# A change to a kernel

A Trainium2 kernel in Tile. Each change is traced through the code before it is run; then its result is given, and at the end why.

## The inputs

From the reference program:

~~~python
D_MODEL = 1024
BATCH = 1
SEQ = 2048
DEPTH = 1
HEAD_DIM = 64
N_ATTN_HEADS = 12
ATTN_WIDTH = N_ATTN_HEADS * HEAD_DIM
N_FOURIER_GROUPS = 4
FOURIER_GROUP_DIM = 64
FOURIER_WIDTH = N_FOURIER_GROUPS * FOURIER_GROUP_DIM
MIX_WIDTH = ATTN_WIDTH + FOURIER_WIDTH
IN_PROJ_WIDTH = 3 * ATTN_WIDTH + FOURIER_WIDTH
DILATED_PATTERNS = ((128, 1), (512, 4), (2048, 16))
N_REL_BUCKETS = 32
REL_MAX_DISTANCE = 1024
D_FF = 2816
CONV_WIDTH = 3
EPS = 1e-6
NEG_INF = -1e30
kernel_name = "hymba_dilated_fnet_convglu_block"
_first_inputs = setup_inputs
_narrow_inputs = setup_inputs
~~~

The reference program's inputs, by name, type and shape:

~~~text
x: float32 [1, 2048, 1024]
norm_mix_gain: float32 [1, 1024]
w_in: float32 [1, 1024, 2560]
attn_out_gain: float32 [1, 768]
rel_bias_table: float32 [32, 12]
fourier_w: float32 [1, 4, 64, 64]
fourier_b: float32 [1, 4, 64]
fourier_out_gain: float32 [1, 256]
w_out: float32 [1, 1024, 1024]
norm_ffn_gain: float32 [1, 1024]
w_gate: float32 [1, 1024, 2816]
w_val: float32 [1, 1024, 2816]
conv_w: float32 [1, 3, 2816]
conv_b: float32 [1, 2816]
w_down: float32 [1, 2816, 1024]
final_norm_gain: float32 [1024]
~~~

## The kernel

This version passes the check below. Parts that the changes do not touch are left out, as marked.

~~~python
import math
from contextlib import ExitStack
import numpy as np
import concourse.bass as bass
import concourse.tile as tile
import concourse.bass_isa as bass_isa
from concourse import mybir
F32 = mybir.dt.float32
F16 = mybir.dt.float16
BF16 = mybir.dt.bfloat16
I32 = mybir.dt.int32
AF = mybir.ActivationFunctionType
OP = mybir.AluOpType
AX = mybir.AxisListType.X
PSUM = bass.MemoryType.PSUM
DRAM = bass.MemoryType.DRAM
S = 2048
D = 1024
NH = 12
HD = 64
NP = NH // 2
KT = D // 128
AW = NH * HD
FW = 256
DFF = 2816
NF = DFF // 128
NK = NF // 2
EPS = 1e-6
# ... lines 29 to 34 stand in the diff
R_MIX, R_ATT, R_FOU, R_FFN, R_CW, R_CB = 0, 8, 14, 16, 24, 24 + 3 * NF
N_ROWS = R_CB + NF
def _shape_constants():
    import jax.numpy as jnp
    nb, max_exact, far = 16, 8, 1024
    hot = np.zeros((32, 3 * 384), np.float32)
    mask = np.zeros((1, 3 * 384), np.float32)
    rel0 = np.arange(384) - 191
    for b, (_, d) in enumerate(BRANCHES):
# ... lines 44 to 60 left out
    hi = tw.astype(np.float16)
    lo = (tw - hi.astype(np.float64)).astype(np.float16)
# ... lines 63 to 76 left out
def sub(ap, off, dims):
    return bass.AP(tensor=ap.tensor, offset=ap.offset + off, ap=dims)
# ... lines 79 to 81 left out
        self.st = block.wst.tile([128, KT, 256], F32, name="wst_v")
# ... lines 83 to 92 left out
        self.s, self.inv = self.b.pow2(self.m, 13, self.tag, reduced=True)
# ... lines 94 to 102 left out
        self.s, self.inv = self.b.pow2(self.b.root(self.m), 13, self.tag, reduced=True)
        return self
    def scale(self, s=None):
        self.b.nc.vector.tensor_scalar(self.st, self.st, self.s[:, 0:1] if s is None else s, None, op0=OP.mult)
    def split(self, w, c0=0):
        nc, k0 = self.b.nc, 0
        for x, eng in zip(w, (nc.vector, nc.gpsimd) if len(w) > 1 else (nc.gpsimd,)):
            src = self.st[:, k0:k0 + x.shape[2], c0:c0 + x.shape[3]]
            nc.scalar.activation(x[:, 0], src, AF.Copy)
            eng.tensor_tensor(x[:, 1], src, x[:, 0], op=OP.subtract)
            k0 += x.shape[2]
        return w, self.inv
def halves(w):
    return [w[:, :, :4], w[:, :, 4:]]
class Block:
    def __init__(self, tc, io, dbg=None, pairs=NP, stop=None):
        self.tc, self.nc, self.io = tc, tc.nc, io
        self.dbg = dbg or {}
        self.pairs = pairs
        self.stop = stop
        self.v_inv = {}
    def all_max(self, amax, name, n=1):
        t = self.small.tile([128, n], F32, name=name + "_a")
        self.nc.gpsimd.partition_all_reduce(t, amax, 128, bass_isa.ReduceOp.absmax)
        return t
    def pow2(self, amax, up, name, n=1, reduced=False):
        nc, sm = self.nc, self.small
        t = amax if reduced else self.all_max(amax, name, n)
        nc.vector.tensor_scalar(t, t, 2.0 ** -90, 2.0 ** 90, op0=OP.max, op1=OP.min)
        p = sm.tile([128, n], F32, name=name + "_p")
        nc.vector.tensor_scalar(p.bitcast(I32), t.bitcast(I32), 0x7F800000, None, op0=OP.bitwise_and)
        s = sm.tile([128, n], F32, name=name + "_s")
        nc.vector.tensor_scalar(s.bitcast(I32), p.bitcast(I32), -1, (254 + up) << 23, op0=OP.mult, op1=OP.add)
        inv = sm.tile([128, n], F32, name=name + "_i")
        nc.vector.tensor_scalar(inv, p, 2.0 ** -up, None, op0=OP.mult)
        return s, inv
# ... lines 139 to 143 left out
    def split(self, hi, lo, src, scale):
        nc = self.nc
        nc.scalar.activation(hi, src, AF.Copy, scale=scale)
        nc.vector.scalar_tensor_tensor(lo, src, scale, hi, op0=OP.mult, op1=OP.subtract)
    def split_w(self, hi, lo, src, scale):
        nc = self.nc
        nc.vector.tensor_scalar(src, src, scale, None, op0=OP.mult)
        nc.scalar.activation(hi, src, AF.Copy)
        nc.gpsimd.tensor_tensor(lo, src, hi, op=OP.subtract)
    def rstd(self, ss, dim, name, unit2=None, width=None):
        nc, sm = self.nc, self.small
        n = ss.shape[-1]
        new = lambda x: sm.tile([128, width or n], F32, name=name + x)[:, :n]
        v = new("_v")
        if unit2 is None:
            nc.vector.tensor_scalar(v, ss, 1.0 / dim, EPS, op0=OP.mult, op1=OP.add)
        else:
            nc.vector.tensor_scalar(v, ss, unit2, 1.0 / dim, op0=OP.mult, op1=OP.mult)
            nc.vector.tensor_scalar(v, v, EPS, None, op0=OP.add)
        y = new("_y")
        nc.scalar.activation(y, v, AF.Sqrt)
        r = new("_r")
        nc.vector.reciprocal(r, y)
        t = new("_t")
        nc.vector.tensor_tensor(t, r, v, op=OP.mult)
        nc.vector.tensor_tensor(t, t, r, op=OP.mult)
        nc.vector.tensor_scalar(t, t, -0.5, 1.5, op0=OP.mult, op1=OP.add)
        nc.vector.tensor_tensor(r, r, t, op=OP.mult)
        return r
    def rsqrt(self, r, v, name):
        nc, sm = self.nc, self.small
        t = sm.tile([128, v.shape[-1]], F32, name=name + "_q")
        tt, ts = nc.vector.tensor_tensor, nc.vector.tensor_scalar
        ts(r.bitcast(I32), v.bitcast(I32), 1, None, op0=OP.arith_shift_right)
        ts(r.bitcast(I32), r.bitcast(I32), -1, 0x5F3759DF, op0=OP.mult, op1=OP.add)
        ts(v, v, -0.5, None, op0=OP.mult)
        for _ in range(3):
            tt(t, r, r, op=OP.mult)
            tt(t, t, v, op=OP.mult)
            nc.vector.scalar_tensor_tensor(r, t, 1.5, r, op0=OP.add, op1=OP.mult)
    def mm3(self, out, lh, ll, rh, rl, first, last):
        t = self.nc.tensor
        t.matmul(out, lh, rh, start=first, stop=False)
        t.matmul(out, lh, rl, start=False, stop=False)
        t.matmul(out, ll, rh, start=False, stop=last)
    def dma(self, dst, src, **kw):
        return self.nc.sync.dma_start(dst, src, **kw)
# ... lines 191 to 197 left out
    def run(self):
        tc, nc, io = self.tc, self.nc, self.io
        with ExitStack() as ctx:
            ec = ctx.enter_context
            self.const = ec(tc.tile_pool(name="const", bufs=1))
            self.dram = ec(tc.tile_pool(name="dram", bufs=1, space=DRAM))
            self.attn_d = self.dram.tile([S, AW], F32, name="attn_d")
            self.x2_d = self.dram.tile([S, D], F32, name="x2_d")
            self.wst = ec(self.pool("wst", 2))
            with ExitStack() as mid:
# ... lines 208 to 217 left out
                self.h2T = ec(self.pool("h2", 1)).tile([128, 2, KT, S], F16, name="h2T")
                self.out_proj()
                if self.stop == "x2":
                    nc.sync.dma_start(self.out_ap, self.x2_d)
                    return
                self.glu()
            with self.pool("smD", 3) as self.small:
                self.down()
    def pool(self, name, bufs, space=None, **kw):
        if space is None:
            return self.tc.tile_pool(name=name, bufs=bufs, reuse_waits="tile", **kw)
        return self.tc.tile_pool(name=name, bufs=bufs, space=space, reuse_waits="tile", **kw)
    def gains(self, first):
# ... lines 231 to 237 stand in the diff
            parts = ((R_ATT, 6, "attn_out_gain"), (R_FOU, 2, "fourier_out_gain"), (R_FFN, 8, "norm_ffn_gain"),
                     (R_CW, 3 * NF, "conv_w"), (R_CB, NF, "conv_b"))
        r0, r1 = parts[0][0], parts[-1][0] + parts[-1][1]
        nc.vector.memset(rows, 0.0)
        for r, n, key in parts:
            self.dma(rows[r:r + n], sub(io[key], 0, [[128, n], [1, 128]]))
        yield
# ... lines 245 to 269 stand in the diff
    def to_T(self, rows_of, dst, kt0, kts, gcol, mk, n_t0, n_t):
        nc = self.nc
        for k in range(kts):
            t = mk()
            for j in range(n_t):
                nc.tensor.transpose(t[:, j * 128:(j + 1) * 128], rows_of[j][:, k * 128:(k + 1) * 128], self.eye)
            sl = slice(n_t0 * 128, (n_t0 + n_t) * 128)
            self.split(dst[:, 0, kt0 + k, sl], dst[:, 1, kt0 + k, sl], t[:, :n_t * 128],
                       self.gs[:, gcol + k:gcol + k + 1])
    def mixer(self):
        tc, nc, io = self.tc, self.nc, self.io
        self.v_d = self.dram.tile([S, NP, 2 * VW], F16, name="v_d")
        self.qk, self.al, self.G = {}, {}, None
        self.acc_d = [None] + [self.dram.tile([NP, S, 2 * RW], F32, name=f"acc_d{b}") for b in (1, 2)]
        with ExitStack() as ctx:
# ... lines 285 to 289 left out
            pv = tc.alloc_tile_pool(name="pv", bufs=1, side="right", reuse_waits="tile")
# ... lines 291 to 309 left out
    def mmtile(self):
        return self.ps.tile([128, 512], F32, name="mm", bufs=self.mm_bufs)
# ... lines 312 to 330 left out
    def project(self, pv):
        nc, io, sm = self.nc, self.io, self.small
        xr = self.tc.alloc_tile_pool(name="xr", bufs=1, side="right", reuse_waits="tile")
        uT = self.uT = [self.fu.tile([128, 2, S], F16, name=f"uT{j}") for j in range(2)]
        rows, stat, W = {}, {}, {}
        def load(c, js=range(4), queue=nc.sync):
            for j in js:
                rows.setdefault(c, []).append(xr.tile([128, D], F32, name="x", bufs=4))
                queue.dma_start(rows[c][j], sub(io["x"], (4 * c + j) * 128 * D, [[D, 128], [1, D]]))
        def squares(c, js):
            if js[0] == 0:
                stat[c] = sm.tile([128, 4], F32, name="xss")
            for j in js:
                sq = xr.tile([128, D], BF16, name="sq")
                nc.scalar.activation(sq, rows[c][j], AF.Square, accum_out=stat[c][:, j:j + 1])
        def norm(c, js):
            r = self.rstd(stat[c][:, js[0]:js[-1] + 1], D, "xr", width=4)
            for i, j in enumerate(js):
                nc.vector.tensor_scalar(rows[c][j], rows[c][j], r[:, i:i + 1], None, op0=OP.mult)
        def turn(c, k):
            self.to_T([x[:, k * 128:(k + 1) * 128] for x in rows[c]], self.hT, k, 1, R_MIX + k, self.mmtile, 4 * c, 4)
        def half_turn(k, h):
            self.to_T([x[:, k * 128:(k + 1) * 128] for x in rows[0][2 * h:2 * h + 2]], self.hT, k, 1, R_MIX + k, self.mmtile,
                      2 * h, 2)
        def fourier_in(c, j):
            o, sl, js = self.mmtile(), slice(c * 512, (c + 1) * 512), slice(j * 128, (j + 1) * 128)
            w = W["f"]
            for k in range(KT):
# ... lines 359 to 370 stand in the diff
        self.eye = self.const.tile([128, 128], F32, name="eye")
        self.dma(self.eye, io["c_eye"])
        wv = self.staged("w_in", 2 * AW, "wv")
        load(0, (2, 3))
        wf = self.staged("w_in", 3 * AW, "wf")
        next(gains)
        w = pv.tile([128, 2, KT, 256], F16, name="w_v")
# ... lines 378 to 381 left out
        for k in range(KT):
# ... lines 383 to 396 left out
        self.mT = [self.qkp.tile([128, 2, S], F16, name=n, bufs=2) for n in ("Tq", "Kd")]
        hooks = {}
        def at(c, part, i, *fns):
            hooks.setdefault((c, part, i), []).extend(fns)
# ... lines 401 to 469 left out
        w, inv = wv
# ... lines 471 to 474 left out
        def products():
            if a == 0:
                self.v_r = pv.tile([128, 2, 4, VW], F16, name="vrow", bufs=2)
                nc.gpsimd.memset(self.v_r[:, :, :, HD:HD + 1], 1.0)
                nc.gpsimd.memset(self.v_r[:, :, :, VW - 1:VW], 0.0)
            keep.append((self.mmtile()[:, :256], self.v_r))
            tok = slice((2 * t2 + a) * 128, (2 * t2 + a + 1) * 128)
            for k in range(KT):
                x = w[k // 4][:, :, k % 4]
                self.mm3(keep[0][0], hT[:, 0, k, tok], hT[:, 1, k, tok], x[:, 0], x[:, 1], k == 0, k == KT - 1)
# ... lines 485 to 494 left out
        st = self.wst.tile([128, 2, KT, 128], F32, name="wst_v")
# ... lines 496 to 500 left out
            self.qk_m = self.small.tile([128, 2], F32, name="am_qk")
# ... lines 502 to 506 left out
        w, m = self.new_wqk(), self.small.tile([128, 2], F32, name="am_qk")
# ... lines 508 to 514 left out
        nc, st = self.nc, self.qk_w
        s, inv = self.pow2(self.qk_m, 13, "wqk", 2, reduced=True)
# ... lines 517 to 594 left out
    def plan(self, p):
        at = lambda n, fn: self.timers.setdefault(40 * p + n, []).append(fn)
# ... lines 597 to 611 left out
        for i, b in enumerate(self.order(p)):
            nxt = (p, self.order(p)[i + 1]) if i < 2 else (n, self.order(n)[0])
            if nxt[0] < self.pairs:
                at(g + 4, lambda nxt=nxt: self.v_blocks(*nxt))
            g += 8 if b == 2 else 16
        if p:
            for q4, load, mix in ((0, 4, 7), (1, 5, 10), (2, 11, 14), (3, 14, 17)):
# ... lines 619 to 633 stand in the diff
        if p == 0 and n < 3:
            return 1
        return 0 if n < 3 else 1 if n >= 32 else 2
    def attention(self, hT, i0):
        nc, tc = self.nc, self.tc
        self.timers, self.pipe, self.R0, self.Ro = {}, [], {}, {}
        self.G = 0
        for p in range(self.pairs):
            self.plan(p)
            fill = self.qk_units(p + 1) if p + 1 < self.pairs else self.fourier
            count = 0
            for b in self.order(p):
                for R, groups, fin in self.batches(p, b):
                    for tiles, h, t0, done in groups:
                        for fn in self.timers.pop(self.G, []):
                            fn()
                        us = [u for u in (next(fill, None) for _ in range(self.share(p, count))) if u]
                        self.step(self.group(p, h, b, tiles, R, t0), fin if done else None, us)
                        self.G += 1
                        count += 1
                        if p + 1 == self.pairs and count == 40:
                            i1 = len(nc.cur_bb.bb.instructions)
                        if p + 2 == self.pairs and count == 40:
# ... lines 657 to 663 stand in the diff
        for i in range(5):
            for fn in self.timers.pop(self.G, []):
                fn()
            n = -(-len(us) // (5 - i))
            self.step(None, None, us[:n])
            us = us[n:]
            self.G += 1
        for g in sorted(self.timers):
            for fn in self.timers[g]:
                fn()
        self.G = None
        self.in_order(i0, i1)
# ... lines 676 to 682 stand in the diff
                    m = 4 * q4 + 2 * g - 1
                    tiles = [(1, 0, m if m >= 0 else "edge"), (1, 0, m + 1)]
                    groups += [(tiles, h, 2 * g, g == 1 and h == 1) for h in range(2)]
                self.R0[p, q4] = R
                yield R, groups, None
        elif b == 1:
            for rho in range(4):
                R = at.tile([128, 4, 2, RW], F32, name="R", bufs=4)
# ... lines 691 to 694 left out
                yield R, groups, lambda R=R, rho=rho: self.rows_dma(R, self.acc_d[1], p * S * 2 * RW, 2 * RW, 4, rho,
                                                                    0, slice(0, 3), 3, out=True)
        else:
            for g in range(4):
                R = at.tile([128, 4, 2, RW], F32, name="R", bufs=4)
# ... lines 700 to 730 left out
    def mix(self, p, q4, eng, put):
        Rs = [self.R0.pop((p, q4))] + self.Ro.pop((p, q4))
        e = self.weigh(Rs)
        if put:
            self.after(1, lambda: self.mixed(p, q4, Rs, e, eng, put))
        else:
            self.mixed(p, q4, Rs, e, eng, put)
# ... lines 738 to 747 left out
    def rows_dma(self, R, dst, base, row, d, r, m0, full, edge, out=False, w=None):
        w = w or row
        L = S // d
        parts = [(slice(0, 128), full, [[d * row, 128], [128 * d * row, full.stop - full.start], [1, w]],
                  (64 + 128 * m0) * d + r)]
# ... lines 753 to 756 left out
        for pp, tt, dims, tok in parts:
# ... lines 758 to 765 left out
        nc, at, ps = self.nc, self.at, self.ps
# ... lines 767 to 769 left out
        hs = slice(h * 64, h * 64 + 64)
# ... lines 771 to 773 left out
        for (_, r, m) in tiles:
# ... lines 775 to 818 left out
        def sums():
            pT = keep["pT"]
            keep["av"] = []
            for j0 in range(0, len(plan), 2):
                av = ps.tile([128, 512], F32, name="av", bufs=2)
                keep["av"].append(av)
                for j in range(2):
                    o, wd, _, pieces = plan[j0 + j]
                    a = j * (HD + 1)
                    for (pp, _, _, blocks) in pieces:
                        for i, n in enumerate(blocks):
                            c = slice(o + i * 128 + pp.start, o + i * 128 + pp.stop)
                            d = av[pp, a:a + HD + 1]
                            self.mm3(d, pT[:, 0, c], pT[:, 1, c], vb[:, n, h, :HD + 1], vb[:, n, h, HD + 1:],
                                     i == 0, i == len(blocks) - 1)
# ... lines 834 to 843 left out
        nc, sm = self.nc, self.small
# ... lines 845 to 853 left out
    def merge(self, p, Rs, e, eng):
        nc, at, sm = self.nc, self.at, self.small
        V = [R.rearrange("p t h r -> p (t h) r") for R in Rs]
# ... lines 857 to 873 left out
        nc, io = self.nc, self.io
# ... lines 875 to 882 left out
        nc, io, sm = self.nc, self.io, self.small
        ch, wb = self.ch, self.wb
        cwf = xr.tile([128, D], BF16, name="sq").bitcast(F32).rearrange("p (a b n) -> p a b n", a=2, b=2)
# ... lines 886 to 904 left out
    def fourier(self, uT, pv, w1):
        nc, io, sm = self.nc, self.io, self.small
        fp = self.tc.alloc_tile_pool(name="fg", bufs=1, side="right", reuse_waits="tile")
# ... lines 908 to 916 left out
        G = fp.tile([128, 16, 256], F32, name="G")
        X = [G[:, r] for r in range(9)]
        Y = [None] + [G[:, 8 + r] for r in range(1, 8)]
        A, B, M = OP.add, OP.subtract, OP.mult
        tt, stt = nc.vector.tensor_tensor, nc.vector.scalar_tensor_tensor
        fb, tw = self.fb, self.tw
        R, zs, gs = RESIDUES, {}, {}
# ... lines 924 to 929 left out
        def parts(i):
            z = fp.tile([128, 2, 768], F16, name="z", bufs=2)
            self.split(z[:, 0, 256:], z[:, 1, 256:], zs[i], 2.0 ** -20)
            nc.vector.tensor_scalar(z[:, :, :256], z[:, :, 512:], -1.0, None, op0=M)
            zs[i] = z
# ... lines 935 to 961 left out
        w2, wo = {}, self.wo_steps
# ... lines 963 to 998 left out
        rows = self.rows16 = {}
# ... lines 1000 to 1025 left out
        for fn in todo:
            fn()
    def dft16(self, fp, X, Y):
        nc = self.nc
        tt = nc.vector.tensor_tensor
        stt = nc.vector.scalar_tensor_tensor
        ts = nc.vector.tensor_scalar
        A, B, M = OP.add, OP.subtract, OP.mult
# ... lines 1034 to 1037 left out
        rows = self.rows16
# ... lines 1039 to 1060 left out
        stt(C2, f, c, b, op0=M, op1=A)
        stt(b, f, -c, b, op0=M, op1=A)
        stt(S2, m, c, M2, op0=M, op1=A)
        stt(M2, m, c, M2, op0=M, op1=B)
# ... lines 1065 to 1071 left out
        stt(g, O2, c, O0, op0=M, op1=A)
        stt(O0, O2, -c, O0, op0=M, op1=A)
        ts(a, O1, k1, None, op0=M)
        stt(a, O3, k3, a, op0=M, op1=A)
# ... lines 1076 to 1083 left out
        stt(g, P2, c, Y4, op0=M, op1=A)
        stt(Y4, P2, c, Y4, op0=M, op1=B)
        ts(a, P1, k3, None, op0=M)
        stt(a, P3, k1, a, op0=M, op1=A)
# ... lines 1088 to 1098 left out
    def fourier_squares(self, fp, rows, e):
        self.fss = self.small.tile([128, 8], F32, name="fss")
        for i in range(8):
            sq = fp.tile([128, 256], BF16, name="sq")
            self.nc.scalar.activation(sq, rows[2 * i + e], AF.Square, accum_out=self.fss[:, i:i + 1])
    def fourier_norm(self):
        nc, ss = self.nc, self.fss
        nc.vector.tensor_scalar(ss, ss, self.kap[:, 2:3], 1.0 / FW, op0=OP.mult, op1=OP.mult)
        nc.vector.tensor_scalar(ss, ss, EPS, None, op0=OP.add)
        r = self.small.tile([128, 8], F32, name="frs")
        self.rsqrt(r, ss, "frs")
        nc.vector.tensor_scalar(r, r, self.kap[:, 0:1], None, op0=OP.mult)
        self.fss = r
    def fourier_scale(self, rows, e):
        for i in range(8):
            t = rows[2 * i + e]
            self.nc.scalar.activation(t, t, AF.Copy, scale=self.fss[:, i:i + 1])
    def fourier_turn(self, rows, e):
        nc = self.nc
        for h in range(2):
            for k in range(2):
                t = self.mmtile()
# ... lines 1121 to 1127 stand in the diff
            self.p_d = self.dram.tile([S, D], F32, name="p_d")
            self.wo_d = self.dram.tile([128, 2, KT, D], F16, name="wo_d")
# ... lines 1130 to 1135 stand in the diff
            if i == 0:
                yield
        nc.vector.tensor_tensor(am[:, 0:1], am[:, 0:1], am[:, 1:2], op=OP.max)
# ... lines 1139 to 1145 stand in the diff
        yield
        for i in range(4):
            w, c = pool.tile([128, 2, KT, 128], F16, name="wo_s"), n * 512 + i * 128
            st[i // 2].split([w], i % 2 * 128)
            for x in range(2):
                self.dma(self.wo_d[:, x, :, c:c + 128], w[:, x])
            yield
    def fourier_out(self):
        nc, io = self.nc, self.io
        w = self.qkp.tile([128, 2, 2, KT, 128], F16, name="wqk").rearrange("p x i k n -> p x i (k n)")
        self.dma(w, self.wo_d[:, :, 6:])
        mT = [self.qkp.tile([128, 2, S], F16, name=n, bufs=2) for n in ("Tq", "Kd")]
        for k in range(2):
            self.dma(mT[k], self.m_d[k])
        out = {}
        def part(t, n):
            if n == 0 and t % 2 == 0:
                out[0] = self.wst.tile([128, KT, 256], F32, name="wst_v").rearrange("p (j k) n -> p j (k n)", j=2)
            o = self.mmtile()
            ts_, ns = slice(t * 128, (t + 1) * 128), slice(n * 512, (n + 1) * 512)
            for k in range(2):
# ... lines 1167 to 1175 stand in the diff
        yield
        for t in range(16):
            for n in range(2):
                yield lambda t=t, n=n: part(t, n)
            if t == 3:
                self.wo = self.wp.tile([128, 2, 6, D], F16, name="wo")
# ... lines 1182 to 1272 stand in the diff
        H = S // 2
        self.a_d = self.dram.tile([NF, 128, S], F32, name="a_d")
        self.a_max = self.gc.tile([128, 3, NF], F32, name="a_max")
        nc.vector.memset(self.a_max[:, 2], 0.0)
        self.wmax = self.gc.tile([128, NF], F32, name="wmax")
        self.winv = self.gc.tile([128, NK], F32, name="winv")
        self.wscl = self.gc.tile([128, NK], F32, name="wscl")
        h = self.h2T
        with ExitStack() as ctx:
            ec = ctx.enter_context
            T = ec(self.pool("T", 1, side="right")).tile([128, 3, 2, 4, H], F16, name="T")
            gp = self.gp = ec(self.pool("gp", 1))
            ps = self.psC = ec(self.pool("psC", 1, PSUM))
            B = {"11": h[:, :, 0:4, :H], "12": h[:, :, 0:4, H:], "21": h[:, :, 4:8, :H], "22": h[:, :, 4:8, H:]}
            B.update(T1=T[:, 0], T2=T[:, 1], T3=T[:, 2], T4=B["12"])
            self.A1 = gp.tile([128, 7, 2, 4, 128], F16, name="A1")
            W = [self.W0, self.glu_weights(1, False)]
            def prod(n, a, b, first=True, last=True, again=False, halves=None):
                for cs in ((0,), (1,)) if halves else ((0, 1),):
                    n = halves[cs[0]] if halves else n
                    for k in range(4):
                        for (x, y) in ((0, 0), (0, 1), (1, 0)):
                            for c in cs:
                                sl = slice(c * 512, (c + 1) * 512)
                                nc.tensor.matmul(bank[n][:, sl], A[:, a, x, k], B[b][:, y, k, sl],
                                                 start=first and k == 0 and (x, y) == (0, 0),
                                                 stop=last and k == 3 and x == 1, skip_group_check=again)
            A, inv = W[0]
            bank = {n: ps.tile([128, H], F32, name=n) for n in "XYZW"}
            for n, a, b in (("X", 0, 1), ("Z", 3, 2)):
                prod(n, a, "11", last=False)
                prod(n, b, "21", first=False)
            for n, a, b in (("Y", 0, 1), ("W", 3, 2)):
                prod(n, a, "12", last=False)
# ... lines 1307 to 1314 stand in the diff
                    gt, val = [go.tile([128, S], F32, name=n) for n in ("gt", "val")]
                else:
                    for n, d in (("X", gt[:, :H]), ("Y", gt[:, H:]), ("Z", val[:, :H]), ("W", val[:, H:])):
                        nc.scalar.activation(d, bank[n], AF.Copy)
                if j:
                    A, inv = W[j % 2]
                    bank = {n: ps.tile([128, H], F32, name=n) for n in "XYZW"}
                    p1 = ga.tile([128, H], F32, name="p1")
                    add, sub_ = OP.add, OP.subtract
# ... lines 1324 to 1352 left out
                    if end:
                        for c in range(2):
                            sl = slice(c * 512, (c + 1) * 512)
# ... lines 1356 to 1358 left out
                        for i in range(2):
                            self.dma(self.at0[i], self.a_d[NK * i][:, :512])
                        self.value(j, 2, None, p1, inv, slice(0, H), slice(H, S))
                    else:
                        tt_(val[:, :H], u2, bank["W"], op=sub_)
                        tt_(u2, bank["Z"], u2, op=add)
                if j + 2 < NF:
                    W[j % 2] = self.glu_weights(j + 2, False)
                if j < NF - 1:
                    self.glu_act(ga, j, gt, val, inv)
                for i in range(j + 1 if j else 0, min(j + 2, NF)):
# ... lines 1370 to 1402 stand in the diff
        for i, key, k0, n in ((0, "w_gate", 0, 8), (2, "w_val", 4, 4), (3, "w_val", 0, 4)):
            nc.sync.dma_start(f[:, i:i + n // 4].rearrange("p s (k n) -> p (s k) n", n=128),
                              sub(io[key], k0 * 128 * DFF + j * 128, [[DFF, 128], [128 * DFF, n], [1, 128]]))
        am = sm.tile([128, 2], F32, name="am_g")
        for i in range(2):
# ... lines 1408 to 1414 stand in the diff
        if plain:
            self.parts(A[:, :4], f)
        else:
            g = self.wst.tile([128, KT, 256], F32, name="wst_v").rearrange("p (s k) n -> p s (k n)", s=4)
            tt = nc.vector.tensor_tensor
            tt(g[:, 0], f[:, 3], f[:, 2], op=OP.add)
            tt(g[:, 1], g[:, 0], f[:, 0], op=OP.subtract)
            tt(g[:, 2], f[:, 0], f[:, 3], op=OP.subtract)
            tt(g[:, 3], f[:, 1], g[:, 1], op=OP.subtract)
            self.parts(A[:, :3], f[:, :3])
            self.parts(A[:, 3:], g)
        return A, inv
    def parts(self, dst, src):
        hi, lo = [dst[:, :, x].rearrange("p s k n -> p s (k n)") for x in range(2)]
        self.nc.scalar.activation(hi, src, AF.Copy)
        self.nc.gpsimd.tensor_tensor(lo, src, hi, op=OP.subtract)
# ... lines 1431 to 1436 left out
    def gate(self, j, t, gt, cw, a, b):
        nc = self.nc
        stt = nc.vector.scalar_tensor_tensor
# ... lines 1440 to 1459 left out
        st = gp.tile([128, D], F32, name="dws")
# ... lines 1461 to 1480 left out
        tt = self.nc.gpsimd.tensor_tensor
# ... lines 1482 to 1495 left out
        sm = self.small
# ... lines 1497 to 1499 left out
        _, ap = self.pow2(am[:, :NK], 0, "amx", NK)
# ... lines 1501 to 1507 left out
    def down(self):
        tc, nc, io, sm = self.tc, self.nc, self.io, self.small
        with ExitStack() as ctx:
# ... lines 1511 to 1555 left out
                ss = sm.tile([128, 2], F32, name="xss")
# ... lines 1557 to 1608 left out
                        g = dp.tile([128, 4, 512], F32, name="sums")
# ... lines 1610 to 1615 left out
                        fg = dp.tile([128, 4, 512], F32, name="sums").rearrange("p s n -> p (s n)")[:, :D]
# ... lines 1617 to 1678 left out
            def last(t, x, p):
# ... lines 1680 to 1683 left out
                add = lambda d, v: nc.gpsimd.tensor_tensor(d, d, v, op=OP.add)
# ... lines 1685 to 1743 left out
    arrays, io = {}, {}
# ... lines 1745 to 1748 left out
        io[n] = nc.dram_tensor(n, a.shape, mybir.dt.from_np(a.dtype), kind="ExternalInput").ap()
# ... lines 1750 to 1753 left out
~~~

## The check

Each version is built for the chip and then run in the instruction-level simulator with its race detector on. The run must end, and the outputs must be finite and agree with the reference within bounds. A version can fail by a data race, a semaphore race, a deadlock, NaN or inf, wrong values, a read of memory that it has not written, or a refusal by the build. The simulator fills memory that was never written with NaN and refuses most reads of bytes that still belong to an earlier tile. Tile gives a tile its slot at its first write; tiles of one tag take their slots in the order in which the code first writes them, while other ready work may be reordered; a deadlock over slots is found when the kernel is built. The race detector takes semaphore waits and drains, with what follows from them, as order. Queue order serves between TensorE's matmuls and transposes, except in the row-tile case below; on another engine it does not order a compute instruction's write after an earlier compute instruction's read, whatever the distance. It also counts as data races, when nothing orders them, two engines on one PSUM bank and 32-partition quadrant, reads included; two matmuls from different row tiles of one tiling mode into one bank and quadrant; and two Pool instructions in which different Q7 cores both read or both write the same 16 partitions, the cores being counted from each operand's start partition. A wait on an engine's compute instruction covers its earlier compute instructions. Most reads of SBUF or PSUM bytes last written under another tensor's name are refused, padding included.

## Change 1, to the kernel above

~~~diff
--- before.py
+++ after.py
@@ -29,6 +29,7 @@
 NEG = -1e30
 IN_W = 3 * AW + FW
 VW = 2 * (HD + 1)
+ROW = 2.0 ** 10
 RW = HD + 2
 RESIDUES = (0, 8, 15, 1, 9, 7, 14, 2, 10, 6, 13, 3, 11, 5, 12, 4)
 BRANCHES = ((128, 1), (512, 4), (2048, 16))
@@ -231,7 +232,7 @@
         nc, io, c = self.nc, self.io, self.const
         rows = self.fu.tile([128, 256], F32, name="fb")[:, :128]
         if first:
-            self.vec, self.gs = c.tile([128, 128], F32, name="vec"), c.tile([128, 24], F32, name="gs")
+            self.vec, self.gs = c.tile([128, 128], F32, name="vec"), c.tile([128, 8], F32, name="gs")
             self.ginv = c.tile([128, 4], F32, name="ginv")
             parts = ((R_MIX, 8, "norm_mix_gain"),)
         else:
@@ -245,25 +246,19 @@
         vec, t = self.vec, self.mmtile()
         nc.tensor.transpose(t[:, :128], rows, self.eye)
         nc.vector.tensor_copy(vec[:, r0:r1], t[:, r0:r1])
-        cuts = ((R_MIX, R_ATT),) if first else ((R_ATT, R_FOU), (R_FOU, R_FFN), (R_FFN, R_CW))
-        gm = self.small.tile([128, 3], F32, name="gm")
+        a, b = (R_MIX, R_ATT) if first else (R_FFN, R_CW)
+        gm = self.small.tile([128, 1], F32, name="gm")
+        nc.vector.tensor_reduce(gm, vec[:, a:b], axis=AX, op=OP.max, apply_absolute_value=True)
+        gm = self.all_max(gm, "gain")
+        yield
+        s, inv = self.pow2(gm, 9, "gain", reduced=True)
         if first:
-            nc.vector.memset(gm, 0.0)
-        for j, (a, b) in enumerate(cuts):
-            nc.vector.tensor_reduce(gm[:, j:j + 1], vec[:, a:b], axis=AX, op=OP.max, apply_absolute_value=True)
-        gm = self.all_max(gm, "gain", 3)
-        yield
-        s, inv = self.pow2(gm, 9, "gain", 3, reduced=True)
-        if first:
-            nc.vector.tensor_scalar(self.gs[:, R_MIX:R_ATT], vec[:, R_MIX:R_ATT], s[:, 0:1], None, op0=OP.mult)
-            nc.vector.tensor_copy(self.ginv[:, 0:1], inv[:, 0:1])
+            nc.vector.tensor_scalar(self.gs, vec[:, a:b], s[:, 0:1], None, op0=OP.mult)
+            nc.vector.tensor_copy(self.ginv[:, 0:1], inv)
         else:
-            nc.vector.tensor_tensor(s[:, 0:1], s[:, 0:1], s[:, 1:2], op=OP.min)
-            nc.vector.tensor_tensor(self.ginv[:, 1:2], inv[:, 0:1], inv[:, 1:2], op=OP.max)
-            nc.vector.tensor_scalar(s[:, 2:3], s[:, 2:3], 0.25, None, op0=OP.mult)
-            nc.vector.tensor_scalar(self.ginv[:, 3:4], inv[:, 2:3], 4.0, None, op0=OP.mult)
-            for j, (a, b) in ((0, (R_ATT, R_FFN)), (2, (R_FFN, R_CW))):
-                nc.vector.tensor_scalar(self.gs[:, a:b], vec[:, a:b], s[:, j:j + 1], None, op0=OP.mult)
+            nc.vector.tensor_scalar(self.ginv[:, 1:2], inv, 4.0, None, op0=OP.mult)
+            nc.vector.memset(self.ginv[:, 2:3], ROW)
+            nc.vector.tensor_scalar(self.ginv[:, 3:4], s, 0.25, None, op0=OP.mult)
         yield
     def staged(self, key, col, tag, queue=None):
         return Staged(self, key, col, tag, queue or self.nc.sync)
@@ -359,12 +354,9 @@
                 self.mm3(o, w[:, 0, k, js], w[:, 1, k, js], self.hT[:, 0, k, sl], self.hT[:, 1, k, sl],
                          k == 0, k == KT - 1)
             return lambda: self.split(uT[j][:, 0, sl], uT[j][:, 1, sl], o, 2.0 ** -19)
-        warm = sm.tile([128, 3], F32, name="gm")
+        warm = sm.tile([128, 2], F32, name="am_qk")
         nc.vector.memset(warm, 0.0)
         nc.scalar.activation(warm[:, 1:2], warm[:, :1], AF.Sqrt)
-        zt = xr.tile([128, D], BF16, name="sq").bitcast(F16)
-        nc.vector.memset(zt[:, :512], 1.0)
-        self.dma(zt[:, 512:].rearrange("p (a b) -> p a b", b=128), zt[:, :512], transpose=True)
         load(0, (0, 1), nc.scalar)
         gains = self.gains(True)
         next(gains)
@@ -619,15 +611,14 @@
                 at(load, lambda q4=q4: self.others(p - 1, q4))
                 at(mix, lambda q4=q4: self.mix(p - 1, q4, self.nc.gpsimd, 4))
         if last:
-            for q4, load, mix, put in ((0, 28, 32, 2), (1, 29, 36, 2), (2, 36, 40, 2), (3, 40, 44, 0)):
+            for q4, load, mix, put in ((0, 28, 32, 2), (2, 29, 36, 2), (1, 36, 40, 2), (3, 40, 44, 2)):
                 at(load, lambda q4=q4: self.others(p, q4))
-                at(mix, lambda q4=q4, put=put: self.mix(p, q4, self.nc.gpsimd if put else self.nc.vector, put))
-            at(37, lambda: self.load_rows(0))
-            at(40, lambda: self.square_rows(0))
-            at(41, lambda: self.scale_rows(0))
-            at(43, lambda: self.turn_rows(0, self.mmtile, range(0, 3)))
-            at(44, lambda: self.turn_rows(0, self.mmtile, range(3, 6)))
-            at(44, lambda: self.load_rows(1))
+                at(mix, lambda q4=q4, put=put: self.mix(p, q4, self.nc.gpsimd, put))
+            at(36, lambda: [self.m_load(n) for n in range(2)])
+            at(40, lambda: self.m_load(2))
+            at(39, lambda: self.m_first(0))
+            at(40, lambda: self.m_first(1))
+            at(41, lambda: self.m_first(2))
     def share(self, p, n):
         if p + 1 == self.pairs:
             return n > 7
@@ -657,7 +648,7 @@
                             assert next(fill, None) is None
                             hT.release()
                             self.wp = tc.alloc_tile_pool(name="wp", bufs=1, side="right", reuse_waits="tile")
-                            self.rows, self.mTs = {}, {}
+                            self.rows, self.mst, self.mT = {}, {}, {}
                             self.fourier = self.fourier_out()
                             next(self.fourier)
         us = list(self.fourier)
@@ -676,7 +667,7 @@
     def batches(self, p, b):
         at = self.at
         if b == 0:
-            for q4 in range(4):
+            for q4 in (0, 2, 1, 3) if p + 1 == self.pairs else range(4):
                 R = at.tile([128, 4, 2, RW], F32, name="R0", bufs=7)
                 groups = []
                 for g in range(2):
@@ -1121,7 +1112,7 @@
                 for j in range(4):
                     nc.tensor.transpose(t[:, j * 128:(j + 1) * 128], rows[8 * h + 2 * j + e][:, k * 128:(k + 1) * 128], self.eye)
                 m = self.mT[k].rearrange("p x (s n) -> p x s n", n=128)[:, :, 8 * h + e:8 * h + e + 7:2]
-                self.split(m[:, 0], m[:, 1], t.rearrange("p (s n) -> p s n", n=128), self.gs[:, R_FOU + k:R_FOU + k + 1])
+                self.split(m[:, 0], m[:, 1], t.rearrange("p (s n) -> p s n", n=128), ROW)
     def out_weights(self, pool, n):
         nc, sm = self.nc, self.small
         if n == 0:
@@ -1130,6 +1121,9 @@
             self.wo_c = self.const.tile([128, 2], F32, name="wo_c")
         am = sm.tile([128, 2], F32, name="am_o")
         st = [self.staged("w_out", n * 512 + i * 256, "wo") for i in range(2)]
+        for i in range(2):
+            nc.gpsimd.tensor_tensor(st[i].st, st[i].st, self.vec[:, R_ATT:R_FFN, None].to_broadcast([128, KT, 256]),
+                                    op=OP.mult)
         yield
         for i in range(2):
             st[i].top(am[:, i:i + 1])
@@ -1139,7 +1133,7 @@
         m = self.all_max(am[:, 0:1], "wo")
         yield
         s, inv = self.pow2(m, 13, "wo", reduced=True)
-        nc.vector.tensor_scalar(self.wo_c[:, n:n + 1], inv, self.ginv[:, 1:2], None, op0=OP.mult)
+        nc.vector.tensor_scalar(self.wo_c[:, n:n + 1], inv, 1.0 / ROW, None, op0=OP.mult)
         for x in st:
             x.inv = inv
             x.scale(s)
@@ -1167,9 +1161,9 @@
                 self.mm3(o, mT[k][:, 0, ts_], mT[k][:, 1, ts_], w[:, 0, k, ns], w[:, 1, k, ns], k == 0, k == 1)
             d = out[0][:, t % 2, ns]
             if n:
-                nc.scalar.activation(d, o, AF.Copy)
+                nc.scalar.activation(d, o, AF.Copy, scale=self.wo_c[:, n:n + 1])
             else:
-                nc.vector.tensor_copy(d, o)
+                nc.vector.tensor_scalar(d, o, self.wo_c[:, n:n + 1], None, op0=OP.mult)
             if n == 1 and t % 2 == 1:
                 src = out[0]
                 self.after(1, lambda: self.dma(sub(self.p_d, (t - 1) * 128 * D, [[D, 128], [128 * D, 2], [1, D]]), src))
@@ -1182,91 +1176,135 @@
             if t > 3 and t % 2 == 0:
                 k = t // 2 - 2
                 self.dma(self.wo[:, :, k], self.wo_d[:, :, k])
-    def tok_dma(self, t, i, dst, w, out=False):
-        parts = [(slice(0, 128), 128 * i - 64)] if i else [(slice(0, 64), 0), (slice(64, 128), S - 64)]
-        for pp, r0 in parts:
+    ORDER = (1, 2, 9, 10, 3, 11, 0, 8, 4, 12, 5, 13, 6, 7, 14, 15)
+    def runs(self, i):
+        if i % 8:
+            return [(slice(0, 128), 128 * i - 64)]
+        return [(slice(0, 64), i * 128), (slice(64, 128), i * 128 + S // 2 - 64)]
+    def tok_dma(self, t, i, dst, w, out=False, queue=None):
+        for pp, r0 in self.runs(i):
             d = sub(dst, r0 * w, [[w, pp.stop - pp.start], [1, w]])
             a, b = (d, t[pp]) if out else (t[pp], d)
-            self.dma(a, b)
-    def load_rows(self, c):
-        self.rows[c] = [self.wp.tile([128, AW], F32, name="mrow", bufs=4) for _ in range(4)]
-        for j in range(4):
-            self.tok_dma(self.rows[c][j], 4 * c + j, self.attn_d, AW)
-    def square_rows(self, c):
-        self.ss = self.small.tile([128, 4], F32, name="mss")
-        for j in range(4):
-            sq = self.wp.tile([128, AW], F32, name="fo", bufs=2)
-            self.nc.scalar.activation(sq, self.rows[c][j], AF.Square, accum_out=self.ss[:, j:j + 1])
-    def scale_rows(self, c):
-        nc, sm, ss = self.nc, self.small, self.ss
-        nc.vector.tensor_scalar(ss, ss, 1.0 / AW, EPS, op0=OP.mult, op1=OP.add)
-        r = sm.tile([128, 4], F32, name="mrs")
-        self.rsqrt(r, ss, "mrs")
-        for j, t in enumerate(self.rows[c]):
-            nc.vector.tensor_scalar(t, t, r[:, j:j + 1], None, op0=OP.mult)
-    def turn_rows(self, c, mk, ks=range(6)):
-        if ks[0] == 0:
-            self.mTs[c] = self.wp.tile([128, 2, 6, 512], F16, name="mT", bufs=2)
-        for k in ks:
-            self.to_T([t[:, k * 128:(k + 1) * 128] for t in self.rows[c]], self.mTs[c], k, 1, R_ATT + k, mk, 0, 4)
+            (queue or self.nc.sync).dma_start(a, b)
+    def m_load(self, n):
+        self.rows[n] = self.wp.tile([128, AW], F32, name="mrow", bufs=3)
+        self.tok_dma(self.rows[n], self.ORDER[n], self.attn_d, AW)
+    def m_square(self, n, ss):
+        self.mst[n] = self.wp.tile([128, 2, AW], F16, name="mst", bufs=2)
+        self.nc.scalar.activation(self.mst[n][:, 0].bitcast(BF16), self.rows[n], AF.Square, scale=AW ** -0.5, accum_out=ss)
+    def m_parts(self, n, r):
+        nc, m, x = self.nc, self.mst[n], self.rows.pop(n)
+        nc.scalar.activation(m[:, 0], x, AF.Copy, scale=r)
+        nc.vector.scalar_tensor_tensor(m[:, 1], x, r, m[:, 0], op0=OP.mult, op1=OP.subtract)
+    def m_turn(self, n):
+        self.mT[n] = self.wp.tile([128, 2, 6, 128], F16, name="mT", bufs=3)
+        self.dma(self.mT[n].rearrange("p x k n -> p (x k) n"), self.mst.pop(n).rearrange("p x n -> p (x n)"),
+                 transpose=True)
+    def m_first(self, i):
+        if i == 0:
+            self.ss = self.small.tile([128, 2], F32, name="mss")
+            for n in range(2):
+                self.m_square(n, self.ss[:, n:n + 1])
+        elif i == 1:
+            r = self.rstd(self.ss, 1, "xr", width=4)
+            self.nc.vector.tensor_scalar(r, r, ROW, None, op0=OP.mult)
+            for n in range(2):
+                self.m_parts(n, r[:, n:n + 1])
+        else:
+            for n in range(2):
+                self.m_turn(n)
     def out_proj(self):
-        tc, nc, io, sm = self.tc, self.nc, self.io, self.small
+        nc, io, sm = self.nc, self.io, self.small
+        H, N = S // 2, len(self.ORDER)
+        self.T_d = self.dram.tile([8, 128, 4, 2, 512], F16, name="T_d")
+        tt, stt = nc.vector.tensor_tensor, nc.vector.scalar_tensor_tensor
         with ExitStack() as ctx:
             ec = ctx.enter_context
             op = ec(self.pool("op", 1))
             ps = ec(self.pool("psB", 1, PSUM))
-            w, mTs, hs = self.wo, self.mTs, {}
-            mk = lambda: ps.tile([128, 512], F32, name="tr", bufs=4)
-            def project(c, j):
-                mT = mTs[c]
-                x = op.tile([128, D], F32, name="x2", bufs=2)
-                p = op.tile([128, D], F32, name="p2", bufs=2)
-                self.tok_dma(x, 4 * c + j, io["x"], D)
-                self.tok_dma(p, 4 * c + j, self.p_d, D)
-                js = slice(j * 128, (j + 1) * 128)
-                for n in range(2):
-                    ns = slice(n * 512, (n + 1) * 512)
-                    o = ps.tile([128, 512], F32, name="o", bufs=4)
-                    for k in range(6):
-                        self.mm3(o, mT[:, 0, k, js], mT[:, 1, k, js], w[:, 0, k, ns], w[:, 1, k, ns], k == 0, k == 5)
-                    nc.vector.tensor_tensor(p[:, ns], o, p[:, ns], op=OP.add)
-                    nc.vector.scalar_tensor_tensor(x[:, ns], p[:, ns], self.wo_c[:, n:n + 1], x[:, ns], op0=OP.mult, op1=OP.add)
-                self.tok_dma(x, 4 * c + j, self.x2_d, D, out=True)
-                sq = self.wp.tile([128, AW], F32, name="fo", bufs=2).bitcast(BF16)[:, :D]
-                ss = sm.tile([128, 1], F32, name="xss")
-                nc.scalar.activation(sq, x, AF.Square, accum_out=ss)
-                r = self.rstd(ss, D, "xr")
-                h = op.tile([128, D], F32, name="h2", bufs=5)
-                nc.vector.tensor_scalar(h, x, r, None, op0=OP.mult)
-                hs.setdefault(c, []).append(h)
-            def turned(c):
-                for k in range(KT):
-                    t = mk()
-                    for j in range(4):
-                        nc.tensor.transpose(t[:, j * 128:(j + 1) * 128], hs[c][j][:, k * 128:(k + 1) * 128], self.eye)
-                    cuts = [(slice(0, 512), 512 * c - 64)]
-                    if c == 0:
-                        cuts = [(slice(0, 64), 0), (slice(64, 128), S - 64), (slice(128, 512), 64)]
-                    for sl, t0 in cuts:
-                        d = slice(t0, t0 + sl.stop - sl.start)
-                        self.split(self.h2T[:, 0, k, d], self.h2T[:, 1, k, d], t[:, sl], self.gs[:, R_FFN + k:R_FFN + k + 1])
-            n = S // 512
-            for c in range(n):
-                project(c, 0)
-                if c + 1 < n:
-                    self.square_rows(c + 1)
-                    self.scale_rows(c + 1)
-                    self.turn_rows(c + 1, mk)
-                if c + 2 < n:
-                    self.load_rows(c + 2)
-                project(c, 1)
-                if c:
-                    turned(c - 1)
-                project(c, 2)
-                if c == n - 1:
+            w, xs, os, hs, st = self.wo, {}, {}, {}, {}
+            gain = op.tile([128, D], F32, name="gain")
+            self.dma(gain, sub(io["norm_ffn_gain"], 0, [[0, 128], [1, D]]))
+            def load(n):
+                x, p = [op.tile([128, D], F32, name=a, bufs=b) for a, b in (("x2", 3), ("p2", 2))]
+                self.tok_dma(x, self.ORDER[n], io["x"], D, queue=nc.scalar)
+                self.tok_dma(p, self.ORDER[n], self.p_d, D, queue=nc.scalar)
+                nc.gpsimd.tensor_tensor(x, x, p, op=OP.add)
+                xs[n] = x
+            def products(n, i):
+                o = os[n, i] = ps.tile([128, 512], F32, name="o", bufs=4)
+                for k in range(6):
+                    self.mm3(o, self.mT[n][:, 0, k], self.mT[n][:, 1, k], w[:, 0, k, i * 512:(i + 1) * 512],
+                             w[:, 1, k, i * 512:(i + 1) * 512], k == 0, k == 5)
+            def add(n, i):
+                y = xs[n][:, i * 512:(i + 1) * 512]
+                stt(y, os.pop((n, i)), self.wo_c[:, i:i + 1], y, op0=OP.mult, op1=OP.add)
+            def h_square(n, ss):
+                self.tok_dma(xs[n], self.ORDER[n], self.x2_d, D, out=True, queue=nc.scalar)
+                st[n] = op.tile([128, 2, D], F16, name="hst", bufs=3)
+                nc.scalar.activation(st[n][:, 0].bitcast(BF16), xs[n], AF.Square, scale=D ** -0.5, accum_out=ss)
+            def h_norm(n, r):
+                hs[self.ORDER[n]] = h = op.tile([128, D], F32, name="h2", bufs=4)
+                stt(h, xs.pop(n), r, gain, op0=OP.mult, op1=OP.mult)
+            def parts(t, x):
+                nc.scalar.activation(t[:, 0], x, AF.Copy)
+                nc.gpsimd.tensor_tensor(t[:, 1], x, t[:, 0], op=OP.subtract)
+            def h_turn(n):
+                t = st.pop(n).rearrange("p x n -> p (x n)")
+                for pp, t0 in self.runs(self.ORDER[n]):
+                    self.dma(self.h2T[:, :, :, t0:t0 + pp.stop - pp.start].rearrange("p x k n -> p (x k) n"), t[pp],
+                             transpose=True)
+            def sums(n):
+                i = self.ORDER[n] % 8
+                if i not in hs or i + 8 not in hs:
+                    return
+                a, b = hs.pop(i), hs.pop(i + 8)
+                lo, hi = slice(0, 512), slice(512, D)
+                tt(a[:, lo], b[:, lo], a[:, lo], op=OP.subtract)
+                tt(b[:, lo], b[:, hi], b[:, lo], op=OP.subtract)
+                tt(b[:, hi], b[:, hi], a[:, lo], op=OP.subtract)
+                tt(a[:, hi], b[:, hi], a[:, hi], op=OP.subtract)
+                for j, x in enumerate((a, b)):
+                    t = op.tile([128, 2, D], F16, name="hst", bufs=3).rearrange("p a (x n) -> p a x n", x=2)
+                    parts(t.rearrange("p a x n -> p x a n"), x.rearrange("p (a n) -> p a n", a=2))
+                    self.dma(self.T_d[i][:, 2 * j:2 * j + 2], t)
+            load(0)
+            load(1)
+            for n in range(N + 1):
+                if n + 3 < N:
+                    self.m_load(n + 3)
+                if n < N:
+                    products(n, 0)
+                    products(n, 1)
+                if n == 10:
                     self.W0 = self.glu_weights(0, True)
-                project(c, 3)
-            turned(n - 1)
+                if n:
+                    add(n - 1, 1)
+                ss = sm.tile([128, 2], F32, name="mss")
+                cols = slice(0 if n + 2 < N else 1, 2 if n else 1)
+                if n + 2 < N:
+                    self.m_square(n + 2, ss[:, 0:1])
+                if n:
+                    h_square(n - 1, ss[:, 1:2])
+                r = self.rstd(ss[:, cols], 1, "xr", width=2)
+                tt(r, r, self.ginv[:, 2 + cols.start:2 + cols.stop], op=OP.mult)
+                if n:
+                    h_norm(n - 1, r[:, cols.stop - cols.start - 1:cols.stop - cols.start])
+                if n + 2 < N:
+                    self.m_parts(n + 2, r[:, 0:1])
+                if n < N:
+                    add(n, 0)
+                if n:
+                    parts(st[n - 1], hs[self.ORDER[n - 1]])
+                if n + 2 < N:
+                    self.m_turn(n + 2)
+                if n:
+                    h_turn(n - 1)
+                if n + 2 < N:
+                    load(n + 2)
+                if n > 1:
+                    sums(n - 2)
+            sums(N - 1)
         self.wp.release()
     def glu(self):
         tc, nc, io = self.tc, self.nc, self.io
@@ -1307,8 +1345,12 @@
                 prod(n, b, "22", first=False)
             go = ec(self.pool("go", 1))
             gt, val = [go.tile([128, S], F32, name=n) for n in ("gt", "val")]
-            with self.pool("tt", 1) as tt:
-                self.h_sums(tt, B)
+            for n, q in (("T2", 3), ("T1", 0), ("T3", 2), ("T4", 1)):
+                for i in range(8):
+                    for pp, t0 in self.runs(i):
+                        t0 %= H
+                        for x in range(2):
+                            self.dma(B[n][:, x, :, t0:t0 + pp.stop - pp.start], self.T_d[i][pp, q, x], transpose=True)
             ga = ec(self.pool("gact", 1))
             for j in range(NF):
                 if j:
@@ -1370,33 +1412,6 @@
                     self.down_scale(gp, i)
                 if j == NF - 2:
                     self.down_first()
-    def h_sums(self, tt, B):
-        nc = self.nc
-        H = S // 2
-        v, g = nc.vector.tensor_tensor, nc.gpsimd.tensor_tensor
-        A_, S_ = OP.add, OP.subtract
-        b = [{n: [B[n][:, y, k] for y in range(2)] for n in B} for k in range(4)]
-        def diff(x, y):
-            t = tt.tile([128, H], F32, name="t", bufs=3)
-            d = tt.tile([128, H], F32, name="d", bufs=2)
-            v(t, x[0], y[0], op=S_)
-            g(d, x[1], y[1], op=S_)
-            v(t, t, d, op=A_)
-            return t
-        def out(dst, t, eng):
-            nc.scalar.activation(dst[0], t, AF.Copy)
-            eng(dst[1], t, dst[0], op=S_)
-        for k in range(4):
-            t1 = diff(b[k]["12"], b[k]["11"])
-            t = tt.tile([128, H], F32, name="t", bufs=3)
-            v(t, b[k]["22"][0], t1, op=S_)
-            v(t, t, b[k]["22"][1], op=A_)
-            out(b[k]["T2"], t, v)
-            out(b[k]["T1"], t1, g)
-        for k in range(4):
-            out(b[k]["T3"], diff(b[k]["22"], b[k]["12"]), v)
-        for k in range(4):
-            out(b[k]["T4"], diff(b[k]["T2"], b[k]["21"]), g)
     def glu_weights(self, j, plain):
         nc, io, sm = self.nc, self.io, self.small
         f = self.wst.tile([128, KT, 256], F32, name="wst_v").rearrange("p (s k) n -> p s (k n)", s=4)
@@ -1408,7 +1423,7 @@
             nc.vector.tensor_reduce(am[:, i:i + 1], f[:, 2 * i:2 * i + 2].rearrange("p s n -> p (s n)"), axis=AX,
                                     op=OP.max, apply_absolute_value=True)
         s, inv = self.pow2(am, 12, "wg", 2)
-        nc.vector.tensor_scalar(inv, inv, self.ginv[:, 3:4], None, op0=OP.mult)
+        nc.vector.tensor_scalar(inv, inv, self.ginv[:, 1:2], None, op0=OP.mult)
         for i in range(2):
             nc.vector.tensor_scalar(f[:, 2 * i:2 * i + 2], f[:, 2 * i:2 * i + 2], s[:, i:i + 1], None, op0=OP.mult)
         A = (self.A1 if j % 2 else self.A0)
~~~

### Trace

1. Hunks in order.
 - `ROW = 2.0 ** 10` is new.
 - `gains`: `gs` shrinks to 8 columns; `gm` has one column; `ginv` columns 1, 2 and 3 get new meanings.
 - `project`: the warm-up transposing DMA is removed and `warm` takes tag `am_qk`.
 - `plan`: the last pair mixes in order 0, 2, 1, 3, all on gpsimd with `put` 2; q4=3 had vector and `put` 0. The row timers become `m_load` and `m_first`.
 - `attention`: new dicts. `batches`: order of `R0`.
 - `fourier_turn`: scale `ROW`. `out_weights`: weights times `vec` columns 8:16. `fourier_out`: the partial product is scaled at evacuation.
 - `out_proj`: rewritten with tags `mrow` 3, `mst` 2, `mT` 3, `x2` 3, `p2` 2, `hst` 3, `h2` 4, `o` 4, and DRAM tile `T_d`.
 - `glu`: T1 to T4 come from `T_d` by transposing DMAs; `h_sums` goes; `glu_weights` uses `ginv[:, 1:2]`.

2. Are the scales consistent? `ginv[:,1]` is `inv`*4, as the old column 3 was. `ginv[:,3]` is `s`*0.25, multiplied into the row factor, and `h_norm` multiplies by the raw `gain`. The attention factor is `ginv[:,2]` = ROW, and `wo_c` = `inv`/ROW. The Fourier half is split by ROW and evacuated with `wo_c`. Both agree. `rstd(…, 1, …)` receives mean squares, because `scale=AW ** -0.5` enters before the square. Closed.

3. Are the columns of `ss` right? At n=0, `cols`=0:1 and `r` has one column. At n=5, `cols`=0:2, attention in 0 and h in 1. At n=14 to 16, `cols`=1:2, `ginv` 3:4, and `r[:, 0:1]` goes to `h_norm`. No unwritten column is read.

4. Do the token ranges cover S? `runs(0)` gives 0..63 and 960..1023; `runs(8)` gives 1024..1087 and 1984..2047; i=1 gives 64..191; i=7 gives 832..959; i=15 gives 1856..1983. All 2048 rows are covered, and rows i and i+8 differ by 1024. `ORDER` contains all 16 values.

5. Are the sums right? a.lo = 12-11 = T1 (q 0). b.lo = 22-12 = T3 (q 2). b.hi = 22-T1 = T2 (q 3). a.hi = T2-21 = T4 (q 1). The glu list reads 3, 0, 2, 1 for T2, T1, T3, T4, which agrees. In `hst` the rearranged axes are a, x, n and `T_d[i][:, 2j:2j+2]` has the same order. T4 overwrites `B["12"]` after the products on "12" in code order, so Tile orders it.

6. Can a tag deadlock? `h2`, four slots: tiles 0 and 2 (tokens blocks 1 and 9) are freed by `sums(2)` at n=4, before `h_norm(4)` at n=5. At the end tiles 12, 13, 14 and 15 are live together, four. `mT[n+2]` needs the slot of n-1, whose products precede it. `mrow` n+3 needs the slot of n, freed by `m_parts(n)`. `o` holds (n-1,1), (n,0), (n,1), three of four. `mst` holds two, each popped by `m_turn`. Closed.

7. Are the transposing DMAs legal? Source and destination are 2-byte, row counts are 64 or 128 (multiples of 16), and offsets in `h2T` and `T` are multiples of 64 elements, 128 bytes. The destination is SBUF and the queue is sync, an HWDGE queue. The Trainium skill's DMA page warns that transposes from two streams corrupt each other; every transpose here is on sync, and the `nc.scalar` ones are plain copies. Closed.

8. Engine legality: the new gpsimd operations read `st`, `vec`, `x`, `p` and `hst`, all SBUF. PSUM `o` is read by vector and scalar only. `vec[:, R_ATT:R_FFN]` is now read in the first stage of `out_weights`; whether `gains(False)` has written it by then depends on lines left out.

9. Who writes `attn_d` before the reads? With pairs=6 the last p is 5, so keys are 200+n. Mixes are at 232, 236, 240 and 244. `m_load(0)` and `m_load(1)` at 236 need blocks 1 and 2 of q4=0. `mix` with `put` defers `mixed` by one, to 233. If the store waits `put`=2 more, it is at 235, before 236. q4=2: mixed 237, store 239, and `m_load(2)` of block 9 is at 240. These fit.

10. q4=3 at 244. The groups use G=200..239 and `for i in range(5)` uses 240..244. The timer at G=244 calls `mix(5, 3, gpsimd, 2)`. Because `if put:` holds, `self.after(1, …)` makes key 245. After the loop G=245, and the tail runs `for g in sorted(self.timers): for fn in self.timers[g]: fn()`. `sorted` fixes the list of keys beforehand. Key 245 is in it, so `mixed` runs.

11. Does `mixed` defer again? It receives `put` as 2 here and 4 for the earlier pairs, so it uses it as an amount, and the only delay mechanism printed is `self.after`. Its body (lines 738 to 747) is left out. If it calls `self.after(put, …)` for the store, the key is 247. That key is not in the sorted list, nothing printed adds 247 before, and `self.G = None` follows with no second pass. The store is then dropped.

12. In the passing code the same tail was safe: q4=3 had `put` 0, took the `else` branch and ran `mixed` at once at 244, while q4=2 at 240 reached 243 at most. The `else` branch is the one this change makes dead. The other new keys (q4=1: 240, 241, 243) are popped inside the loop.

13. The consequence: blocks 12 to 15 of `attn_d` for the last pair of heads would have no writer. `m_load(9)` in `out_proj` reads block 12, rows 1472..1599, all `AW` columns, including the last 128. Those DRAM bytes were never written.

14. Weighing. The scales, sums, ranges, slots and transposes close. Two points rest on unprinted bodies: the stage at which `vec` is ready, and the second delay of q4=3. The latter is stronger, since a numeric `put` of 2 or 4 has little use but a delay and the drain cannot see a newly made key. Forecast: a read of `attn_d` rows that were never written, in `m_load(9)`; the main doubt is the unseen body of `mixed`.

Verdict before the run: it reads memory that it has not written, or goes out of bounds (chance of passing: 42 in 100).

### Result

The version produced NaN or inf.

~~~text
NonfiniteError: attn_d_60 has 16384 nan elements, 16.666666666666664%
~~~

## Trying a fix

Steps 10 to 13 found this fault. The 16384 NaN elements of `attn_d_60` are 128 rows by 128 columns, one sixth of a 128 by `AW` read. Likely the store of `mix(5, 3, …)` gets key 247, so the drain must also run keys made while draining.

~~~diff
--- before.py
+++ after.py
@@ -660,6 +660,6 @@
             us = us[n:]
             self.G += 1
-        for g in sorted(self.timers):
-            for fn in self.timers[g]:
+        while self.timers:
+            for fn in self.timers.pop(min(self.timers)):
                 fn()
         self.G = None
~~~

The drain now pops the smallest key until none is left, so key 245 runs `mixed` and a store it registers at 247 runs too, before `out_proj` loads block 12. No tile or byte is added. The doubt is the left-out delay: a store of q4=0 at 236 instead of 235 would come after `m_load(0)` and leave the same count. Faults in the rewritten `out_proj` may also have been hidden. Chance of passing: 66 in 100.

The patched version passed the check.

The pass confirms that the drain left work undone, and it rules out the forecast's doubt about `m_load(0)`, whose timers did not move. Key 247 stays a guess at the left-out body of `mixed`. The patched version was not run on a chip. The patch cures the fault and gives up no part of the change. `put` 0 for q4=3 would be another place. `self.G` stays at 245 while draining, so new keys count from there.

## Why change 1 failed

The deciding rule is in the code: `sorted(self.timers)` copies the keys before the first callback runs, so a key made during the drain is not visited. The passing kernel had the same tail and was protected by `put` 0 for q4=3, which ran `mixed` at once at 244. A chip would be harmed too: with no store in the program it would normalise and project stale DRAM contents.

The trace in hindsight. The cause was reached: steps 10 to 12 decided it, and step 13 named the block and the columns that a dropped store leaves without a writer.

Steps 9, 11 and 14 rested on the unprinted body of `mixed`. The run of the patched version bears out work registered during the drain, though the amount of the second delay stays likely. Step 8 left open when `vec` is written; the patched version keeps that access, so the check accepts it.

To carry over. When a change adds or lengthens a deferral near the end of a hand-made timer schedule, add up every chained delay. Then check that the last callback is registered before the final drain takes its list of keys, or that the drain also runs callbacks registered while it drains. A loop over `sorted(...)` of the timers does not run one registered under a new key.
